# A change to a kernel

A Trainium2 kernel in raw Bass. Each change is traced through the code before it is run; then its result is given, and at the end why.

## The inputs

From the reference program:

~~~python
D_MODEL = 1024
BATCH = 1
SEQ = 128
DEPTH = 2
DEC_BATCH = 1
DEC_SEQ = 1024
PAST_LEN = 128
GRID_W = 64
HEAD_DIM = 64
N_EVEN = (DEPTH + 1) // 2
N_ODD = DEPTH // 2
Q_BLOCK = 128
A_HEADS = D_MODEL // 128
A_KV_HEADS = A_HEADS // 4
A_WINDOW = 128
A_BLOCK = 128
ROPE_BASE = 10000.0
HY_CH = D_MODEL // 2
HY_ORDER = 2
HY_SHORT = 3
HY_EMB = 33
HY_FILT_W = 64
HY_FAST_DECAY = 0.3
HY_SLOW_DECAY = 1.5
HY_DECAY_TARGET = 1e-2
HY_SHIFT = 0.05
C_HEADS = D_MODEL // 128
C_SHORT = 3
C_CHUNK = 64
D_HEADS = D_MODEL // 128
NA_KH_MAX = 8
NA_KW = 16
N_EXPERTS = 16
EC_CAPACITY = 2
MOE_D_FF = D_MODEL
EPS = 1e-6
NEG_INF = -1e30
A_Q_W = A_HEADS * HEAD_DIM
A_KV_W = A_KV_HEADS * HEAD_DIM
EVEN_IN = A_Q_W + 2 * A_KV_W + 3 * HY_CH
EVEN_MIX = A_Q_W + HY_CH
C_W = C_HEADS * HEAD_DIM
D_W = D_HEADS * HEAD_DIM
ODD_IN = 4 * C_W + 4 * C_HEADS + 3 * D_W
ODD_MIX = C_W + D_W
kernel_name = 'hybrid_diffusion_trunk_step'
~~~

The reference program's inputs, by name, type and shape:

~~~text
x_prompt: float32 [1, 128, 1024]
x_sample: float32 [1, 1024, 1024]
cache_attn_k: float32 [1, 1, 128, 2, 64]
cache_attn_v: float32 [1, 1, 128, 2, 64]
state_delta: float32 [1, 1, 2, 8, 64, 64]
cache_na_k: float32 [1, 1, 128, 8, 64]
cache_na_v: float32 [1, 1, 128, 8, 64]
c: float32 [1, 1024]
c_ctx: float32 [1024]
w_ada: float32 [2, 1024, 6144]
b_ada: float32 [2, 6144]
norm_mix: float32 [2, 1024]
norm_ffn: float32 [2, 1024]
norm_final: float32 [1024]
even_w_in: float32 [1, 1024, 2304]
even_w_out: float32 [1, 1024, 1024]
attn_sink: float32 [1, 8]
hy_conv_w: float32 [1, 3, 1536]
hy_conv_b: float32 [1, 1536]
hy_w1: float32 [1, 33, 64]
hy_b1: float32 [1, 64]
hy_w2: float32 [1, 64, 64]
hy_b2: float32 [1, 64]
hy_w3: float32 [1, 64, 2048]
hy_freq: float32 [1, 64]
hy_skip: float32 [1, 2, 512]
odd_w_in: float32 [1, 1024, 3616]
odd_w_out: float32 [1, 1024, 1024]
gdn_conv_w: float32 [1, 3, 1536]
gdn_a_log: float32 [1, 2, 8]
gdn_dt_bias: float32 [1, 2, 8]
gdn_norm: float32 [1, 64]
na_rpb: float32 [1, 8, 15, 31]
moe_router: float32 [2, 1024, 16]
moe_w_gate: float32 [2, 16, 1024, 1024]
moe_w_up: float32 [2, 16, 1024, 1024]
moe_w_down: float32 [2, 16, 1024, 1024]
~~~

## The kernel

This version passes the check below. Parts that the changes do not touch are left out, as marked.

~~~python
import math
from contextlib import ExitStack
import numpy as np
import concourse.bass as bass
from concourse import mybir
F32 = mybir.dt.float32
U32 = mybir.dt.uint32
F32R = mybir.dt.float32r
ALU = mybir.AluOpType
ACT = mybir.ActivationFunctionType
AX = mybir.AxisListType
P = 128
# ... lines 13 to 20 left out
BANK = 512
# ... lines 22 to 226 left out
def project(nc, io, keep, l):
    even = l == 0
# ... lines 229 to 243 left out
    with Stage(nc, f"proj{l}") as s:
# ... lines 245 to 348 left out
        def _(act):
            norm.scalar(act, lambda eng, t: eng.wait_ge(x_in[t], 16))
            for n, (k, at, width, _) in enumerate(chunks):
                act.wait_ge(norm.taken, n + 1)
                nc.scalar.activation(hT_high[:, k, at:at + width], hT_raw[n % 3][:, 0:width], ACT.Copy).then_inc(hT_up, 1)
            for n in range(TMN):
# ... lines 355 to 357 left out
                nc.scalar.activation(out[n % 4][:], banks[n % 6][:, 0:tmw], ACT.Copy).then_inc(tm_done, 1)
            act.wait_ge(pads, 2)
            n = TMN
            for c in range(CC):
                if c >= 2:
                    act.wait_ge(zf_done, c - 1)
                for g in range(3):
                    act.wait_ge(mm_done, n + 1)
                    for lo, hi, to in ((g * TG, min((g + 1) * TG, TS), 1), (max(g * TG, TS), (g + 1) * TG, 2)):
                        if lo < hi:
                            ins = nc.scalar.activation(z[c % 2][:, lo + to:hi + to], banks[n % 6][:, lo - g * TG:hi - g * TG], ACT.Copy)
# ... lines 369 to 421 left out
class AttnPlan:
    def __init__(self, l):
        self.l = l
        self.even = l == 0
# ... lines 426 to 437 left out
        self.units = [(g, h) for g in range(len(self.groups)) for h in range(8)]
# ... lines 439 to 442 left out
    def columns(self, g):
        t, keys, cached = self.groups[g]
        return P * (len(keys) + cached)
def attention(nc, io, keep, l):
    plan = AttnPlan(l)
    even, W, nkc = plan.even, plan.W, plan.nkc
# ... lines 449 to 452 left out
    units, groups = plan.units, plan.groups
    with Stage(nc, f"attn{l}") as s:
# ... lines 455 to 469 left out
        attention_setup(nc, io, keep, plan, locals())
        attention_units(nc, io, keep, plan, locals())
def attention_setup(nc, io, keep, plan, m):
    l, even, nkc, W = plan.l, plan.even, plan.nkc, plan.W
# ... lines 474 to 478 left out
    with Stage(nc, f"attnset{l}") as s:
# ... lines 480 to 539 left out
        def _(act):
# ... lines 541 to 543 left out
            for n in range(NT):
                act.wait_ge(turned, n + 1)
                nc.scalar.activation(QT[:, :, n * P:(n + 1) * P], pq[n % 2][:].rearrange("p (j t) -> p j t", j=4),
                                     ACT.Copy, scale=HD ** -0.5).then_inc(q_taken, 1)
            if not even:
                act.wait_ge(bias_done, 2)
                nc.scalar.activation(m["bias_mid"][:, 4:8, 1:8, :], m["bias"][:, 4:8, 3:10, :], ACT.Copy)
# ... lines 551 to 610 left out
def attention_units(nc, io, keep, plan, m):
    l, even, W, units, groups = plan.l, plan.even, plan.W, plan.units, plan.groups
    tok, QT, KT, CKT, cv, sink, sc_sb, SB, v_at = (m[x] for x in ("tok", "QT", "KT", "CKT", "cv", "sink", "sc_sb", "SB", "v_at"))
    NU, NG, WB = len(units), len(groups), -(-W // BANK) * BANK
    RT = 2 if even else 1
    row0 = 0 if even else MIX
    with Stage(nc, f"attnrun{l}") as s:
# ... lines 618 to 623 left out
        pT = s.sb("pT", [P, 2, W])
# ... lines 625 to 630 left out
        p_turned, pT_done, pv_done, rinv_done, o_done, o_turned, oT_done = (
            s.sem(n) for n in ("p_turned", "pT_done", "pv_done", "rinv_done", "o_done", "o_turned", "oT_done"))
# ... lines 633 to 656 left out
        for u in range(NU):
# ... lines 658 to 661 left out
        def slot_free(eng, what):
            n = turns.index(what)
            if n >= RT:
                kind, i = turns[n - RT]
                eng.wait_ge(pT_done if kind == "p" else oT_done, i + 1)
            return pt[n % RT]
        def slot(what):
            return pt[turns.index(what) % RT]
        def scores(pe, u):
            g, h = units[u]
            t, keys, cached = groups[g]
            j, half = plan.chunk_half(h)
# ... lines 674 to 677 left out
            at, kv = W - plan.columns(g), plan.kv_chunk(h)
# ... lines 679 to 689 left out
        def turn_probs(pe, u):
            n = plan.columns(units[u][0]) // P
# ... lines 692 to 695 left out
            mm.then_inc(p_turned, 1)
        def values(pe, u):
            g, h = units[u]
            t, keys, cached = groups[g]
            at = P * plan.kv_chunk(h) + HD * plan.chunk_half(h)[1]
# ... lines 701 to 705 left out
            pe.wait_ge(pT_done, u + 1)
            for i, v in enumerate(tiles):
                mm = nc.tensor.matmul(po[:, h, :], pT[:, u % 2, i * P:(i + 1) * P], v, start=i == 0, stop=i == len(tiles) - 1)
            mm.then_inc(pv_done, 1)
        def turn_outputs(pe, g):
            dst = slot_free(pe, ("o", g))
            pe.wait_ge(o_done, g + 1)
            for j in range(4):
                mm = nc.tensor.transpose(dst[:, j * P:(j + 1) * P], o_sb[:, g % 2, 2 * j:2 * j + 2, :], keep.ident[:])
            mm.then_inc(o_turned, 1)
        @blk.tensor
        def _(pe):
            scores(pe, 0)
            scores(pe, 1)
            for u in range(NU):
                turn_probs(pe, u)
                if u + 2 < NU:
                    scores(pe, u + 2)
                if u >= 1:
                    values(pe, u - 1)
                if u % 8 == 1 and u >= 8:
                    turn_outputs(pe, u // 8 - 1)
                if even and u in m_units:
                    g = m_units.index(u)
                    for r in range(4 * (g % 2), 4 * (g % 2) + 4):
                        pe.wait_ge(m_in[r], 16 * (g // 2 + 1))
                    if g:
                        pe.wait_ge(m_taken, g)
                    side_by_side(nc, keep.silu, m_ring[4 * (g % 2):4 * (g % 2) + 4], [m_bank(q) for q in range(4)], m_mm)
            values(pe, NU - 1)
            turn_outputs(pe, NG - 1)
            if even:
                pe.wait_ge(m_taken, MG)
                for i, rows in enumerate((64, 96)):
                    pe.wait_ge(m_flat_in[i], 16)
                    nc.tensor.transpose(pm[i][:].rearrange("p a b -> p (a b)")[:, 0:rows], m_flat[i][:], keep.ident[0:rows, 0:rows]).then_inc(m_turned, 1)
        @blk.vector
        def _(dve):
            parts = 0
            def take_probs(u):
                n = plan.columns(units[u][0])
                if u >= 2:
                    dve.wait_ge(pv_done, u - 1)
                dve.wait_ge(p_turned, u + 1)
                nc.vector.tensor_copy(pT[:, u % 2, 0:n], slot(("p", u))[:, 0:n]).then_inc(pT_done, 1)
            def take_outputs(g):
                dve.wait_ge(exp_done, 8 * (g + 1))
                nc.vector.reciprocal(rinv[:, g % 2, :], rs[:, g % 2, :]).then_inc(rinv_done, 1)
                dve.wait_ge(rinv_done, g + 1)
                dve.wait_ge(pv_done, 8 * (g + 1))
                if g >= 2:
                    dve.wait_ge(o_turned, g - 1)
                nc.vector.tensor_tensor(o_sb[:, g % 2], po[:], rinv[:, g % 2, :].unsqueeze(2).broadcast_to([P, 8, HD]), ALU.mult).then_inc(o_done, 1)
            for u in range(NU + 2):
                if u < NU:
                    g, h = units[u]
                    t, keys, cached = groups[g]
                    n = plan.columns(g)
                    at = W - n
                    dve.wait_ge(sc_done, u + 1)
                    if u >= SB:
                        dve.wait_ge(exp_done, u - SB + 1)
                    if u >= 4:
                        dve.wait_ge(exp_done, u - 3)
                    red = mx[:, u % 4:u % 4 + 1]
                    if even:
                        band = m["band"]
                        mask = band[:, 512:896] if g == 0 else band[:, 0:n]
                        nc.vector.tensor_tensor_reduce(out=sc_sb[:, u % SB, at:W], in0=psc[u % 2][:, at:W], in1=mask, scale=1.0,
                                                       scalar=sink[:, h:h + 1], op0=ALU.add, op1=ALU.max, accum_out=red).then_inc(red_done, 1)
                    elif not cached:
                        nc.vector.tensor_tensor_reduce(out=sc_sb[:, u % SB, at:W], in0=psc[u % 2][:, at:W], in1=m["zeros"][:, 0:n], scale=1.0,
                                                       scalar=-3e38, op0=ALU.add, op1=ALU.max, accum_out=red).then_inc(red_done, 1)
                    else:
                        r0 = 2 * t
                        first = 2 * keys[0] - r0
                        nrow = 2 * len(keys)
                        src = m["bias_mid"][:, h, :, :] if nrow == 10 else m["bias"][:, h, first + 6:first + 6 + nrow, :]
                        nc.vector.tensor_tensor_reduce(out=sc_sb[:, u % SB, W - P:W], in0=psc[u % 2][:, W - P:W], in1=m["zeros"][:], scale=1.0,
                                                       scalar=-3e38, op0=ALU.add, op1=ALU.max, accum_out=mx1[:, u % 4:u % 4 + 1]).then_inc(red_part, 1)
                        parts += 1
                        dve.wait_ge(red_part, parts)
                        nc.vector.tensor_tensor_reduce(out=sc_sb[:, u % SB, at:W - P], in0=psc[u % 2][:, at:W - P], in1=src.rearrange("p r c -> p (r c)"), scale=1.0,
# ... lines 789 to 795 stand in the diff
            if even:
                dve.wait_ge(m_turned, 1)
                coefficients(nc, keep, 0, 1, pm[0][:].rearrange("p a b -> p (a b)"), KD, 4 * KD)
                dve.wait_ge(m_turned, 2)
                for n in range(2):
                    coefficients(nc, keep, 1, n, pm[1][:].rearrange("p a b -> p (a b)"), 3 * KD * n, 6 * KD)
        @blk.scalar
        def _(act):
            def take_turned(g):
                if g >= 2:
# ... lines 806 to 811 stand in the diff
                act.wait_ge(neg_done, u + 1)
                if u >= 2:
                    act.wait_ge(p_turned, u - 1)
                if h == 0 and g >= 2:
                    act.wait_ge(rinv_done, g - 1)
# ... lines 817 to 822 stand in the diff
                    g = m_units.index(u - 1)
                    act.wait_ge(m_mm, 4 * (g + 1))
                    if g >= 2:
                        act.wait_ge(m_added, g - 1)
# ... lines 827 to 832 stand in the diff
            for g in range(MG):
                if g == 0:
                    pool.wait_ge(m_bias_in, 64)
                pool.wait_ge(m_taken, g + 1)
                at = slice(4 * g * MW, 4 * (g + 1) * MW)
                nc.gpsimd.tensor_tensor(m_rows[:, at], m_part[:, g % 2, :], m_rows[:, at], ALU.add).then_inc(m_added, 1)
        @blk.sync
        def _(sp):
            if even:
                m_load(sp, 0)
                m_load(sp, 1)
                for c in range(2):
                    sp.dma_start(m_rows[c:c + 1, 0:6 * D - FIRST], io["b_ada"][0:1, FIRST:6 * D]).then_inc(m_bias_in, 16)
                    sp.dma_start(m_rows[c:c + 1, 6 * D - FIRST:12 * D - FIRST], io["b_ada"][1:2, :]).then_inc(m_bias_in, 16)
            def rows_out(sp, layer):
                rest = 6 * D - FIRST
                at, width = ((0, rest), (rest, 6 * D))[layer]
                sp.wait_ge(m_added, (rest // (4 * MW), MG)[layer])
                dst = io["mrow"][layer, :, 6 * D - width:6 * D]
                sp.dma_start(dst, m_rows[:, at:at + width]).then_inc(m_out, 16)
                sp.wait_ge(m_out, 16 * (layer + 1))
                sp.dma_start(m_flat[layer][:], dst.rearrange("c (j p) -> c j p", p=P)).then_inc(m_flat_in[layer], 16)
            loads = 2
            for g, (t, _, _) in enumerate(groups):
                while loads < MG and m_units[loads - 2] <= 8 * g + 8:
                    sp.wait_ge(m_mm, 4 * (loads - 1))
                    m_load(sp, loads)
                    loads += 1
                if even and g == 5:
                    rows_out(sp, 0)
                if even and g == NG - 1:
                    rows_out(sp, 1)
                sp.wait_ge(oT_done, g + 1)
                sp.dma_start(io["mixT"][l][row0:row0 + MIX, t * P:(t + 1) * P].rearrange("(j p) t -> p j t", p=P), oT[:, g % 2]).then_inc(out[g % 2], 16)
            for i in range(2):
                sp.wait_ge(out[i], 16 * len(range(i, NG, 2)))
SIN_TURN = 2.0 * math.pi
TURN_HI = 6.28125
TURN_LO = SIN_TURN - TURN_HI
ROUND = 1.5 * 2.0 ** 23
PI_DOWN = 3.1415925
def hyena_filters(nc, io, keep):
    FW = 64
    with Stage(nc, "filt") as s:
        feats = s.sb("feats", [33, T])
        w1 = s.sb("w1", [33, FW])
        w2 = s.sb("w2", [FW, FW])
        w3 = s.sb("w3", [FW, 4 * MIX])
        cols = s.sb("cols", [FW, 3])
        fb = s.sb("fb", [FW, 2])
        arg = s.sb("arg", [FW, T])
        turns = s.sb("turns", [FW, T])
        hid = [s.sb(f"hid{i}", [FW, T]) for i in range(2)]
        win = s.sb("win", [P, NT, MIX])
        win_b = s.sb("win_b", [P, 2, MIX])
        A = s.sb("A", [P, 2, MIX])
        B = s.sb("B", [P, 2, MIX])
        absA = s.sb("absA", [P, 2, MIX])
        absB = s.sb("absB", [P, 2, MIX])
        taps = s.sb("taps", [P, NT, 2, 2 * MIX])
        ones = s.sb("ones", [P, P])
        sums_sb = s.sb("sums", [P, 2 * MIX])
        cf = s.sb("cf", [P, 2, NTS, 512])
        cfp = s.sb("cfp", [P, 2, P])
        first = s.sb("first", [P, 2, MIX])
        res = s.sb("res", [P, 2, 2, MIX])
        bk = [s.ps(f"b{i}", [P, BANK]) for i in range(2)]
        hp = s.ps("hp", [P, 4, MIX])
        sp_ = s.ps("sum", [P, 2, MIX])
        small_in, w3_in, win_in, cf_in = s.sem("small_in"), s.sem("w3_in"), s.sem("win_in"), s.sem("cf_in")
        hid_mm, arg_done, red, sin_done = s.sem("hid_mm"), s.sem("arg_done"), s.sem("reduced"), s.sem("sin_done")
        chain, h_done, ab_done, abs_done, abs_sum, taps_done, sum_done = (
            s.sem(n) for n in ("chain", "h_done", "ab_done", "abs_done", "abs_sum", "taps_done", "sum_done"))
        sum_taken, sum_turned, inv_taken = s.sem("sum_taken"), s.sem("sum_turned"), s.sem("inv_taken")
        dft_done, first_done, res_done, ones_set = s.sem("dft_done"), s.sem("first_done"), s.sem("res_done"), s.sem("ones_set")
        res_out = [s.sem(f"res_out{i}") for i in range(2)]
        blk = s.block()
        spans = [(0, 512), (512, 512), (1024, 128)]
        jobs = [(q, o, cs) for q in range(4) for o in range(2) for cs in range(2)] + [(8, o, cs) for o in range(2) for cs in range(2)]
        @blk.sync
# ... lines 913 to 982 left out
        def _(act):
# ... lines 984 to 999 left out
            for n, (q, o, cs) in enumerate(jobs):
# ... lines 1001 to 1003 left out
                nc.scalar.activation(first[:, n % 2, :], hp[:, 2 * (n % 2), :], ACT.Copy).then_inc(first_done, 1)
# ... lines 1005 to 1067 left out
def hyena_signals(nc, io, keep):
# ... lines 1069 to 1071 left out
    with Stage(nc, "hyena") as s:
# ... lines 1073 to 1177 left out
        def _(act):
            for r, (g, o) in enumerate(runs):
                for n in range(nt0[r], nt0[r + 1]):
# ... lines 1181 to 1184 left out
                    nc.scalar.activation(eoT[0:g.rows, t, part, :], bk[n % 2][0:g.rows, :], ACT.Copy).then_inc(turn_taken, 1)
                for c in range(NCH):
# ... lines 1187 to 1191 left out
                    nc.scalar.activation(odd[:, n % 2, 0:g.half], pair(n)[1][:, 0:g.half], ACT.Copy, scale=keep.tap_scale[:, g.i, at:at + 1]).then_inc(odd_done, 1)
# ... lines 1193 to 1247 left out
def mix_out(nc, io, keep, l, wall, split):
    w = io["even_w_out" if l == 0 else "odd_w_out"][0].rearrange("(k p) n -> p k n", p=P)
    with Stage(nc, f"out{l}") as s:
# ... lines 1251 to 1353 left out
        def _(act):
            def round_mix(t):
# ... lines 1356 to 1358 left out
                nc.scalar.activation(split.mix[0][t % 2][:], split.mix_raw[t % RAW][:], ACT.Copy).then_inc(mix_up, 1)
# ... lines 1360 to 1363 left out
            for k in range(KD):
                act.wait_ge(wo_in[k], 16)
                nc.scalar.activation(split.wo[0][:, k, :], wo_raw[:, k, :], ACT.Copy).then_inc(wo_up, 1)
# ... lines 1367 to 1370 left out
            for n in range(3):
                nc.scalar.activation(logT[:, n * TG:(n + 1) * TG], router_bank(n), ACT.Copy).then_inc(log_taken, 1)
# ... lines 1373 to 1442 left out
def experts(nc, io, keep, l, wall):
    FC = D // P
    weights = [io[n][l] for n in ("moe_w_gate", "moe_w_up", "moe_w_down")]
    with Stage(nc, f"moe{l}") as s:
# ... lines 1447 to 1449 left out
        slot = [s.sb(f"slot{i}", [P, 1], U32) for i in range(2)]
# ... lines 1451 to 1481 left out
        def set_slots(pool, e, par):
            nc.gpsimd.tensor_copy(slot[par][:], keep.slot_s[:, bass.ds(e, 1)])
            nc.gpsimd.tensor_copy(slotp[par][:], keep.slot_p[0:CAP_P, bass.ds(e, 1)]).then_inc(slot_set, 1)
        def fetch(pool, par):
            for dst, sl in ((xg, slot), (xgp, slotp)):
                nc.gpsimd.indirect_dma_start(out=dst[par][:], out_offset=None, in_=io["xn"],
                                             in_offset=bass.IndirectOffsetOnAxis(ap=sl[par][:, 0:1], axis=0)).then_inc(xg_in[par], 16)
        def add_back(pool, par):
            for src, sl in ((ys, slot), (yp, slotp)):
# ... lines 1491 to 1574 left out
        def _(act):
            with act.Fori(0, E // 2) as i:
                for j in range(2):
# ... lines 1578 to 1580 left out
                    for f in range(FC):
                        act.wait_ge(d_mm, i * (2 * FC) + (j * FC + f + 1))
                        nc.scalar.activation(yT[:, f, :], bk[(2 * FC + f) % 3][:, 0:SLOTS], ACT.Copy).then_inc(yT_done, 1)
# ... lines 1584 to 1668 left out
def delta_prepare(nc, io, keep, m):
    kv, QT, KT, beta, g, gc, egc, begc, incl, S = (m[x] for x in ("kv", "QT", "KT", "beta", "g", "gc", "egc", "begc", "incl", "S"))
    with Stage(nc, "gdnp") as s:
# ... lines 1672 to 1735 left out
        def _(act):
# ... lines 1737 to 1750 left out
            for t in range(NT):
                act.wait_ge(turned, t + 1)
                nc.scalar.activation(kv[:, t, 1, :], bv[t % 2][:], ACT.Copy).then_inc(v_taken, 1)
# ... lines 1754 to 1763 left out
            for t in range(NT):
                act.wait_ge(back, t + 1)
                at = slice(t * P, (t + 1) * P)
                nc.scalar.activation(QT[:, :, at], bq[t % 2][:].rearrange("p (j t) -> p j t", j=4), ACT.Copy).then_inc(back_taken, 1)
                nc.scalar.activation(KT[:, :, at], bkk[t % 2][:].rearrange("p (j t) -> p j t", j=4), ACT.Copy).then_inc(back_taken, 1)
# ... lines 1769 to 1804 left out
def delta_blocks(nc, io, keep, m):
    QT, KT, gc, beta, own = (m[x] for x in ("QT", "KT", "gc", "beta", "own"))
    with Stage(nc, "gdna") as s:
# ... lines 1808 to 1881 left out
        def _(act):
            for i in range(2):
                act.wait_ge(row_turned, i + 1)
                nc.scalar.activation(rows[:, i, :], pk[i][:, 0, :], ACT.Copy)
                nc.scalar.activation(rest[:, i, :], pk[i][0:ROWS - P, 4, :], ACT.Copy).then_inc(row_taken, 1)
            for t in range(NT):
                for dst, bank, mm, out, taken in ((kk, pk, kk_mm, kk_out, kk_taken), (qk, pq, qk_mm, qk_out, qk_taken)):
# ... lines 1889 to 1893 left out
                    nc.scalar.activation(by_head(dst[t % 2]), by_bank(bank[t % 2]), ACT.Copy).then_inc(taken, 1)
# ... lines 1895 to 1938 left out
def delta_chunks(nc, io, keep, m):
# ... lines 1940 to 1945 left out
    with Stage(nc, "gdnc") as s:
# ... lines 1947 to 1955 left out
        W = s.sb("W", HW)
# ... lines 1957 to 2078 left out
        def _(act):
            for n in range(-1, N_IT):
                live = n >= 0
                p = n + 1
                for li in range(LEVELS):
                    if live:
                        t, d, _ = items[n]
                        for hg in range(2):
# ... lines 2087 to 2089 left out
                            for h in range(4 * hg, 4 * hg + 4):
                                ins = nc.scalar.activation(W[:, h, :], ba[hg][:, h % 4, :], ACT.Copy, scale=beta[:, t, d, h:h + 1])
                            ins.then_inc(W_taken, 1)
                            if li:
                                act.wait_ge(T_turned, tt(n, li, hg))
                                nc.scalar.activation(TT[n % 2][:, 4 * hg:4 * hg + 4, :], bb[hg][:], ACT.Copy).then_inc(TT_done, 1)
# ... lines 2096 to 2230 left out
def delta_outputs(nc, io, keep, m):
    o = m["o"]
    with Stage(nc, "gdno") as s:
# ... lines 2234 to 2254 left out
        def _(act):
# ... lines 2256 to 2265 left out
            for t in range(NT):
# ... lines 2267 to 2269 left out
                nc.scalar.activation(oT[:, t % 2], bt[t % 2][:].rearrange("p (j t) -> p j t", j=4), ACT.Copy).then_inc(taken, 1)
# ... lines 2271 to 2331 left out
    none, before, after = np.zeros((P, P), f), np.where(j >= i, f(0), f(NEG)), np.where(j <= i, f(0), f(NEG))
# ... lines 2333 to 2424 left out
~~~

## The check

Each version is built for the chip and then run in the instruction-level simulator with its race detector on. The run must end, and the outputs must be finite and agree with the reference within bounds. A version can fail by a data race, a semaphore race, a deadlock, NaN or inf, wrong values, a read of memory that it has not written, or a refusal by the build. The simulator fills memory that was never written with NaN and refuses most reads of bytes that still belong to an earlier tile.

## Change 1, to the kernel above

~~~diff
--- before.py
+++ after.py
@@ -789,7 +789,7 @@
                                                        scalar=mx1[:, u % 4:u % 4 + 1], op0=ALU.add, op1=ALU.max, accum_out=red).then_inc(red_done, 1)
                     dve.wait_ge(red_done, u + 1)
                     nc.vector.tensor_scalar(neg[:, u % 4:u % 4 + 1], red, -1.0, None, ALU.mult).then_inc(neg_done, 1)
-                if 1 <= u <= NU:
+                if even and 1 <= u <= NU:
                     take_probs(u - 1)
                 if u >= 9 and (u - 9) % 8 == 0:
                     take_outputs((u - 9) // 8)
@@ -806,6 +806,12 @@
                     act.wait_ge(out[g % 2], 16 * (g // 2))
                 act.wait_ge(o_turned, g + 1)
                 nc.scalar.activation(oT[:, g % 2], slot(("o", g))[:, 0:BANK].rearrange("p (j t) -> p j t", j=4), ACT.Copy).then_inc(oT_done, 1)
+            def take_probs(u):
+                n = plan.columns(units[u][0])
+                if u >= 2:
+                    act.wait_ge(pv_done, u - 1)
+                act.wait_ge(p_turned, u + 1)
+                nc.scalar.activation(pT[:, u % 2, 0:n], slot(("p", u))[:, 0:n], ACT.Copy).then_inc(pT_done, 1)
             for u in range(NU):
                 g, h = units[u]
                 at = W - plan.columns(g)
@@ -817,6 +823,8 @@
                 end = W + 1 if even else W
                 nc.scalar.activation(prob[:, u % 2, at:end], sc_sb[:, u % SB, at:end], ACT.Exp, bias=neg[:, u % 4:u % 4 + 1],
                                      accum_out=rs[:, g % 2, h:h + 1]).then_inc(exp_done, 1)
+                if not even and u >= 1:
+                    take_probs(u - 1)
                 if u % 8 == 3 and u >= 8:
                     take_turned(u // 8 - 1)
                 if even and u - 1 in m_units:
@@ -827,6 +835,8 @@
                     for q in range(4):
                         ins = nc.scalar.activation(m_part[:, g % 2, q * MW:(q + 1) * MW], m_bank(q), ACT.Copy)
                     ins.then_inc(m_taken, 1)
+            if not even:
+                take_probs(NU - 1)
             take_turned(NG - 1)
         @blk.gpsimd
         def _(pool):
~~~

### Trace

1. The hunks.
- Hunk 1: the VectorE `take_probs(u - 1)` runs only when `even`. In the odd layer it removes the copy `pt` to `pT`, its waits on `pv_done` and `p_turned`, and its `pT_done` increment.
- Hunk 2: a ScalarE `take_probs` with the same waits and slices, an `ACT.Copy`, incrementing `pT_done`.
- Hunk 3: odd layer, `take_probs(u - 1)` after the Exp of unit u, u >= 1.
- Hunk 4: odd layer, `take_probs(NU - 1)` before `take_turned(NG - 1)`.

2. Even layer: VectorE keeps every copy and ScalarE gains none. Its streams are unchanged.

3. Counts, odd layer (`RT = 1`, one slot `pt[0]`). ScalarE copies units 0..NU-2 in the loop and NU-1 after it: NU increments of 1, in unit order, from one queue. `pT_done >= u + 1` still means unit u is copied.

4. Legality. ScalarE reads PSUM and writes SBUF. The Trainium skill, "ScalarE: Activation LUTs", states that copy is in every table set, so no switch away from Exp arises. `pT` is declared without a dtype, and the same `ACT.Copy` form already fills `oT` from the same slot.

5. Buffer `pT`. The write to half u%2 follows `act.wait_ge(pv_done, u - 1)`, the completion of `values(u - 2)`, that half's last reader. `values` reads after `pe.wait_ge(pT_done, u + 1)`. For u = 0, 1 the halves are fresh. Both directions are ordered.

6. Slot `pt[0]`. The read follows `act.wait_ge(p_turned, u + 1)`. The next TensorE write goes through `slot_free`, which waits on `pT_done` or `oT_done` of the previous turn. Both readers are now ScalarE. The construction of `turns` and the body of `turn_probs` are left out; the printed issue order is p0..p9, o0, p10..p17, o1.

7. Deadlock, first trips. ScalarE: Exp0, Exp1, take0, Exp2, take1, Exp3, take2. TensorE: sc0, sc1, tp0, sc2, tp1, sc3, val0, tp2. Exp1 needs `neg_done >= 2`, from sc1, issued before tp0. take0 needs tp0, fed by Exp0. tp1 needs take0. Exp2 needs `p_turned >= 1` and sc2, which sits before tp1. take2 needs `pv_done >= 1`: val0 precedes tp2 and needs only take0. In general Exp(u) needs sc(u), issued after tp(u-2), which needs take(u-3), earlier in the ScalarE queue. No cycle here.

8. Group boundary. TensorE trip 9: tp9, sc11, val8, to0. VectorE `take_outputs(0)` at trip 9 waits `exp_done >= 8` and `pv_done >= 8` (val7, TensorE trip 8, needs take7 after Exp8): met. `turn_outputs(0)` calls `slot_free(("o", 0))`, previous turn p9, so `pT_done >= 10`: take9, after Exp10, which needs sc10 (trip 8) and `p_turned >= 9`. take9 needs tp9 and val7. All reachable, so to0 issues.

9. After to0, tp10 needs the slot: previous turn o0, so `oT_done >= 1`. That increment comes from `take_turned(0)`, issued when `u % 8 == 3 and u >= 8`, at u = 11. ScalarE trip 11 is now Exp11, `take_probs(10)`, `take_turned(0)`. Exp11 passes (sc11, `p_turned >= 10`). Does `take_probs(10)` pass? It waits `p_turned >= 11`, the increment of tp10. tp10 waits `oT_done >= 1`, and `take_turned(0)` stands behind `take_probs(10)` in the same ScalarE stream. A cycle: ScalarE waits on TensorE, TensorE on ScalarE. In the passing code the copy of unit 10 blocked only VectorE, so ScalarE reached `take_turned(0)` right after Exp11.

10. Does the cycle depend on the unseen `turns`? With `RT = 1` both turns use `pt[0]`, and the printed TensorE order puts to0 between tp9 and tp10; `slot_free` is the printed guard of that slot, and `take_turned(0)` reads o0 from it. The group count is left out; `turn_outputs(pe, u // 8 - 1)` and `g >= 2` branches imply several groups, and two groups (NU = 16) already include trip 11.

11. Removed VectorE waits. `take_probs` gave VectorE `p_turned >= u` and `pv_done`. The reuse of `sc_sb` and `mx` has its own `exp_done` waits; `neg` at trip u follows `exp_done >= u - 3`; `take_outputs` waits on `pv_done` itself. The `rs` reuse keeps `rinv_done`. Nothing before trip 11 loses its order.

12. Tail. `take_probs(NU - 1)` then `take_turned(NG - 1)` matches tp(NU-1), val(NU-1), to(NG-1), but it is never reached.

13. Weighing. No race or illegal operand appears before unit 10. The cycle of step 9 is fixed by program order on two queues and holds on every schedule. The layer 1 attention stage should hang with ScalarE at `p_turned >= 11` and TensorE at `oT_done >= 1`.

Verdict before the run: it deadlocks (chance of passing: 4 in 100).

### Result

The version deadlocked.

~~~text
DeadlockException: Deadlock detected!
simulate(): machine quiescent with 7 timeline(s) still parked — deadlock:
  Core 0: PE waits for ACT, ACT waits for PE.
  The program has branches, so an instruction said to be still to come may never run.
  Core 0: PE is stuck at I-16630 (EventSemaphore, just before kernel.py:695): attnrun1_oT_done (Sem229) is 0 and must be >= 1. ACT I-18396 (Activation, kernel.py:808) would add 1, but comes 1 instruction after I-18394, where ACT is stuck; 8 more instructions would add to it.
  Core 0: ACT is stuck at I-18394 (Activation, kernel.py:814): attnrun1_p_turned (Sem235) is 10 and must be >= 11. PE I-16635 (Matmult, kernel.py:695) would add 1, but comes 5 instructions after I-16630, where PE is stuck; 61 more instructions would add to it.
  Core 0: DVE is stuck at I-17819 (EventSemaphore, just before kernel.py:784): attnrun1_sc_done (Sem240) is 12 and must be >= 13. PE I-16639 (Matmult, kernel.py:688) would add 1, but comes 8 instructions after I-16630, where PE is stuck; 59 more instructions would add to it.
  Core 0: PL is stuck at I-18828 (EventSemaphore, just before kernel.py:56): barrier_Pool_Activation_PE_DVE_SP_gather (Sem96) is 0 and must be >= 4. SP I-18825 (Drain, just after kernel.py:876) would add 1, but comes 11 instructions after I-18795, where SP is stuck; 63 more instructions would add to it.
  ... the rest is left out
~~~

## Trying a fix

Step 9 found it: ACT is parked with `p_turned` at 10, needing 11, in `take_probs(10)`; PE with `oT_done` at 0, needing 1. The repair must put `take_turned(0)` ahead of that copy on ScalarE, matching the TensorE order p9, o0, p10.

~~~diff
--- before.py
+++ after.py
@@ -824,8 +824,8 @@
                 nc.scalar.activation(prob[:, u % 2, at:end], sc_sb[:, u % SB, at:end], ACT.Exp, bias=neg[:, u % 4:u % 4 + 1],
                                      accum_out=rs[:, g % 2, h:h + 1]).then_inc(exp_done, 1)
+                if u % 8 == 3 and u >= 8:
+                    take_turned(u // 8 - 1)
                 if not even and u >= 1:
                     take_probs(u - 1)
-                if u % 8 == 3 and u >= 8:
-                    take_turned(u // 8 - 1)
                 if even and u - 1 in m_units:
                     g = m_units.index(u - 1)
~~~

At trip 11 `take_turned(0)` needs `o_turned >= 1`. That turn needs `take_probs(9)`, done at trip 10, and `o_done` from VectorE trip 9. Its `oT_done` then frees the slot for turn 10. Later groups repeat this, the tail order already agrees, and all counts stay the same. The even layer runs the same instructions. The left-out waits in `scores` and `values` could still hide a second cycle or a race that the removed VectorE waits covered, but none is apparent. Chance of passing: 93 in 100.

The patched version passed the check.

The pass confirms that with `take_turned` ahead of `take_probs` the odd-layer stage ends and the outputs agree; the patched version was not run on a chip. The patch cures the fault. It adds no wait and gives up no part of the change: the copy of unit 10 now stands behind that of o0, an order the single slot already forced. The forecast left the left-out waits in `scores` and `values` open; the run ended without a race there.

## Why change 1 failed

The rule comes from the code: one engine that drains a single slot must take the turns in the order in which TensorE fills them. With `RT = 1`, `slot_free` holds each turn until the previous one has been copied out. Before the change, the copies of the two kinds of turn stood on two engines, VectorE and ScalarE, so the copy of unit 10 and its wait did not stand in front of the copy of o0.

A chip would hang too (not run): the cycle follows from program order, and the Trainium skill, "Debugging Trainium Hangs", names unsatisfiable semaphore waits as a cause of hangs.

The trace in hindsight. Step 9 decided it: it named both waits as the message gives them.

Steps 6 and 10 rested on the left-out `turns` and body of `turn_probs`; the message confirms that TensorE waits on `oT_done` before that increment of `p_turned`. Step 10 left the group count open: `oT_done` has 1 + 8 = 9 increments and `p_turned` 10 + 1 + 61 = 72, so there are 9 groups and 72 units. The patched version keeps the moved copy and the removed VectorE waits, so the legality of the operands in step 4, steps 5 and 11 and the tail order of step 12 hold in the simulator.

To carry over. When a copy out of a shared PSUM slot moves to an engine that already drains that slot, list the producer's order of turns and check that the engine's merged stream takes them in the same order. Run the first group boundary by hand, where the two kinds of turn interleave.
